# A change to a kernel

A Trainium2 kernel in raw Bass. Each change is traced through the code before it is run; then its result is given, and at the end why.

## The inputs

From the reference program:

~~~python
D_MODEL = 1024
BATCH = 1
SEQ = 256
DEPTH = 2
GRID_W = 64
CTX_LEN = 256
HEAD_DIM = 64
NORM_EPS = 1e-6
POOL_WIDTH = D_MODEL // 4
POOL_WINDOWS = (2, 4, 8, 16)
POOL_GROUP = POOL_WIDTH // 4
GLA_WIDTH = D_MODEL // 4
GLA_DK = 64
GLA_DV = 64
GLA_HEADS = GLA_WIDTH // GLA_DV
GLA_GATE_RANK = 16
GLA_GATE_NORM = 16.0
GLA_CHUNK = 64
ATTN_WIDTH = D_MODEL // 2
ATTN_Q_HEADS = ATTN_WIDTH // HEAD_DIM
ATTN_KV_HEADS = ATTN_Q_HEADS // 4
ATTN_KV_WIDTH = ATTN_KV_HEADS * HEAD_DIM
Q_BLOCK = 128
ROPE_THETA = 10000.0
MLP_HIDDEN = 4 * D_MODEL
IN_SIZES = (POOL_WIDTH,
            GLA_HEADS * GLA_DK, GLA_HEADS * GLA_DK,
            GLA_WIDTH, GLA_WIDTH,
            GLA_GATE_RANK, GLA_GATE_RANK,
            ATTN_WIDTH, ATTN_KV_WIDTH, ATTN_KV_WIDTH)
IN_WIDTH = sum(IN_SIZES)
MIX_WIDTH = POOL_WIDTH + GLA_WIDTH + ATTN_WIDTH
FOX_HEADS = 4
FOX_HEAD_DIM = 64
MOBA_HEADS = 4
MOBA_HEAD_DIM = 64
MOBA_BLOCK = 256
MOBA_TOPK = 3
MOBA_Q_CHUNK = 32
MLA_HEADS = 8
def setup_inputs(seed=0):
    out = dict(first_inputs(seed))
    for name, value in second_inputs(seed + 1).items():
        if name != "x":
            out[name + "_2"] = value
    return out
def setup_inputs(seed=0):
    import zlib
    import numpy as np
    out = dict(_drawn_inputs(seed))
    spreads = {}
    factors = {'g_mix': 3.351,
     's_pool': 3.046,
     'b_gate': 8.0,
     'g_gla': 8.0,
     'g_q': 8.0,
     'g_k': 8.0,
     'g_q_lat_2': 4.394}
    for name, (base, spread) in spreads.items():
        noise = np.random.default_rng([zlib.crc32(name.encode()), seed]).standard_normal(out[name].shape)
        drawn = base * np.exp(spread * noise) if base else spread * noise
        out[name] = __import__('jax').numpy.asarray(drawn.astype(out[name].dtype))
    for name, factor in factors.items():
        out[name] = (out[name] * factor).astype(out[name].dtype)
    return out
~~~

## The kernel

This version passes the check below. Parts that the changes do not touch are left out, as marked.

~~~python
import math
import numpy as np
import concourse.bass as bass
from concourse import mybir
from contextlib import ExitStack
D = 1024
P = 128
KT = D // P
L = 2
S = 256
TS = S // P
MODC = 512
# ... lines 13 to 37 left out
    at, out = 0, {}
# ... lines 39 to 47 left out
    at = sum(BATCHES[:b])
# ... lines 49 to 56 left out
def loads():
# ... lines 58 to 62 left out
    for l in range(L):
# ... lines 64 to 66 left out
        out += [("out1", l, h) for h in range(2)]
# ... lines 68 to 81 left out
    at, out = [0] * NSLOT, {}
# ... lines 83 to 85 left out
    return out
LANDED = landed()
SPLITS = [key for key in PLACE if key not in MODS]
def in1_jobs(l):
    out = []
    for c, (c0, c1) in enumerate(CH1):
        for t in range(4):
            lo, hi = 0, c1 - c0
            if l == L - 1 and t >= 2 and c not in (0, 2):
                continue
            out.append((c, t, lo, hi, "va"[len(out) % 2]))
    return out
def jobs_until(l, c):
    return sum(job[0] < c for job in in1_jobs(l))
def gate_tiles(l, j, behind):
    n = j - jobs_until(l, 1) - behind
    return [n, n + 1] if n in (0, 2) else []
def pairs1(l):
    return [(2 * s + q, hp, 256 * s) for s in range(2 if l < L - 1 else 1) for q in range(TS) for hp in range(4)]
def steps1(l):
    out = []
    for p, pair in enumerate(pairs1(l)):
        if pair[2] == 0:
            out += [[(p, 0)], [(p, 1)]]
        elif p % 2 == 0:
            out += [[(p, 0), (p + 1, 0)], [(p, 1), (p + 1, 1)]]
    return out
def placed(l, p, e):
# ... lines 114 to 120 stand in the diff
AHEAD = 4
STATES = [((2, 3), (3, 2)), ((3, 0), (2, 1)), ((0, 1), (1, 0))]
SCALE2 = {"fox": 1.0, "moba": 0.125, "mla": 96.0 ** -0.5}
def counter():
    seen = {}
    def nth(sem, k=1):
        seen[sem.name] = seen.get(sem.name, 0) + k
        return seen[sem.name]
    return nth
def trunks(nc, a, out):
    f32 = mybir.dt.float32
    f32r = mybir.dt.float32r
    ALU = mybir.AluOpType
    ACT = mybir.ActivationFunctionType
    X_AXIS = mybir.AxisListType.X
    ctx = ExitStack()
    with ctx:
        def sb(name, shape):
            return ctx.enter_context(nc.sbuf_tensor(name, shape, f32))
        def sem(name):
            return ctx.enter_context(nc.semaphore(name))
        base = -(-nc.sbuf_base // 32) * 32
        actT = sb("actT", [P, KT, 512])
        ring = sb("ring", [P, NSLOT, SLOT])
        arena = sb("arena", [P, ARENA])
        actT_r = nc.alloc_sbuf_tensor_at("actT_r", [P, KT, 512], f32r, offset=base)
        ring_r = nc.alloc_sbuf_tensor_at("ring_r", [P, NSLOT, SLOT], f32r, offset=base + 4 * KT * 512)
        arena_r = nc.alloc_sbuf_tensor_at("arena_r", [P, ARENA], f32r, offset=base + 4 * (KT * 512 + NSLOT * SLOT))
# ... lines 149 to 172 left out
        ss = sb("ss", [P, 48])
        rsum = sb("rsum", [P, 8])
        mx = sb("mx", [P, 8])
        nm = sb("nm", [P, 8])
        rinv = sb("rinv", [P, 4])
        def const(name):
            at, n = cons_at[name]
            return cons[:, at:at + n]
        ident = const("ident")
        ones = const("ones")
        gcol = cols[:, 24:88].rearrange("p (w l k) -> p w l k", w=4, l=2)
        spool = cols[:, 88:92].rearrange("p (l g) -> p l g", l=2)
        def carve(start, *shape, buf=arena):
            n = int(np.prod(shape))
            v = buf[:, start:start + n]
            assert start + n <= ARENA, (start, shape)
            if len(shape) == 2:
                v = v.rearrange("p (a b) -> p a b", a=shape[0])
            elif len(shape) == 3:
                v = v.rearrange("p (a b c) -> p a b c", a=shape[0], b=shape[1])
            return v
        xn = carve(0, 4, D)
        u = carve(0, 4, AV)
        V1 = carve(4 * AV, 4, P)
        M = carve(8320, KT, 512)
        mT = carve(8320 + 6 * 512, 2, 512)
        gate1 = t5
        bT = zspare[:, :].rearrange("p (j n) -> p j n", j=4)
# ... lines 201 to 209 stand in the diff
        def features(t):
            at = (AQ, AQ + 256) if t % 2 == 0 else (GK, GQ)
            both, rest_ = u[:, :, at[0]:at[0] + 256], u[:, :, at[1]:at[1] + 256]
            return both, both[:, :, 0:P], both[:, :, P:2 * P], rest_[:, :, 0:P], rest_[:, :, P:2 * P]
        qT = actT[:, 0:4, :]
        kT = actT[:, 4:6, :]
        Pr = actT[:, 6:8, :]
        hid_hi = carve(0, 4, KT, P, buf=arena_r)
        hid_lo, hid_lo_r = carve(4096, 4, KT, P), carve(4096, 4, KT, P, buf=arena_r)
        act_lo, act_lo_r = carve(8320, KT, 512), carve(8320, KT, 512, buf=arena_r)
        act2_lo, act2_lo_r = actT[:, :, S:2 * S], actT_r[:, :, S:2 * S]
        tmpx = params[:, 0:1024].rearrange("p (a n) -> p a n", a=2)
        y2 = params[:, 0:2048].rearrange("p (t n) -> p t n", t=2)
        lat = carve(0, 2, LAT)
        cqT = carve(840, 2, S)
        ckvT = carve(1352, S)
        qa = carve(1608, 8, 66)
        ka = carve(2136, 8, 66)
        qkm = carve(2664, 2, 512)
        qcT = carve(0, 8, S)
        kcT = carve(2048, 8, S)
        vfm = carve(4096, 2, 8, 65)
        qfT = carve(5136, 4, S)
        kfT = carve(6160, 4, S)
        SP = carve(7184, 2, 512)
        ql = carve(8208, 2, 768)
        kc = carve(9744, 2, 768)
        vv = carve(11280, 2, 8, 65)
        lf = carve(12320, 2, 4)
        lft = carve(12328, 2, 4)
# ... lines 240 to 248 left out
        mix_hi2 = [carve(8208, 4, S, buf=arena_r), carve(0, 4, S, buf=arena_r)]
        mix_lo2 = [carve(9232, 4, S, buf=arena_r), carve(1024, 4, S, buf=arena_r)]
        hid2_hi = carve(0, 22, S, buf=arena_r)
        hid2_lo, hid2_lo_r = carve(5632, 22, S), carve(5632, 22, S, buf=arena_r)
# ... lines 253 to 259 left out
        names = """cons_in slot_read par_in ga_in m_filled t5_stored t5_in out_stored
            v_filled v_emptied a_filled a_emptied s_filled s_emptied g_filled g_emptied v_step a_step
            gla_ready ms_ready rstd_ready pool_ready cexp_ready cT_ready sums_ready modT_ready
            x_in gf_in x_ready sq_ready xn_ready zlog_ready la_ready exps_in exps_out qk_ready
            ke_ready AT_ready gexp_ready aq_ready nm_ready mixt_ready hid_ready hsq_ready whi_ready w_ready acth_ready act_ready actp_ready
            fneg_ready flog_ready lf_ready qa_ready lat_ready heads_ready p2_ready sg_ready mixh_ready late_in half_ready gsq_ready p_filled p_emptied rinv_ready high_ready spread_ready""".split()
        (cons_in, slot_read, par_in, ga_in, m_filled, t5_stored, t5_in, out_stored,
         v_filled, v_emptied, a_filled, a_emptied, s_filled, s_emptied, g_filled, g_emptied, v_step, a_step,
         gla_ready, ms_ready, rstd_ready, pool_ready, cexp_ready, cT_ready, sums_ready, modT_ready,
         x_in, gf_in, x_ready, sq_ready, xn_ready, zlog_ready, la_ready, exps_in, exps_out, qk_ready,
# ... lines 270 to 289 left out
        def upper(key):
            if key[0] == "out1" and key[2] == 0:
# ... lines 292 to 331 left out
        def _(sp):
# ... lines 333 to 335 left out
            for key in LOADS:
# ... lines 337 to 372 left out
                elif kind in ("out1", "out2"):
                    w = a["w_out"] if kind == "out1" else a["w_out_2"]
# ... lines 375 to 397 left out
        def _(pe):
# ... lines 399 to 451 left out
            def fill():
                if not due:
                    return
                key = due.pop(0)
                b = next(b for b in range(2 * L + 1) if key in batch(b))
                at = batch(b).index(key)
                through()
                if at == 0 and b > 0:
                    pe.wait_ge(sums_ready, b)
                slot_wait(pe, key)
                w = slot(key).rearrange("p (k n) -> p k n", n=MODC)
                c = cpad[:, 0 if key[0] == "mod1" else 1, :, 30 - 2 * at:62 - 2 * at]
                for i in range(KT):
                    g = 32 * (i % 4)
                    mm(MB[g:g + 32, :], c[:, i, :], w[:, i, :], at == 0 and i < 4,
                       key == batch(b)[-1] and i >= 4, m_filled if i == KT - 1 else None)
            def mod_columns(b):
                n = 2 * len(batch(b))
                pe.wait_ge(sums_ready, b + 1)
                bk, filled = take("v")
                for j in range(4):
                    mm(bk[:, 32 * j:32 * j + n], part_sums[:, b % 2, j * P:(j + 1) * P], const("each32")[:, 0:n],
                       inc=filled if j == 3 else None)
# ... lines 475 to 492 left out
            def beside_in1(l, j):
                if j == jobs_until(l, 1):
# ... lines 495 to 521 left out
            def decays(l):
                b, filled = take("a")
                for t in range(4):
                    for j in range(4):
                        mm(b[:, 4 * t + j:4 * t + j + 1], la[:, t, j * P:(j + 1) * P], const("up16")[:, P - 1:P],
                           inc=filled if t == 3 and j == 3 else None)
                for t in range(4):
                    b, filled = take("a")
                    mm(b[:, 0:256], const("after16"), la[:, t, 0:256])
                    mm(b[:, 256:512], const("before16"), la[:, t, 256:512], inc=filled)
                mark["dec", l] = k["a"] - 4
            def gated_heads(l):
                done("v", mark["job", l, len(in1_jobs(l)) - 1][0])
                done("a", mark["job", l, len(in1_jobs(l)) - 1][1])
                tiles = tiles1(l)
                for col in (GQ, GK):
                    for hp in range(2):
                        b, filled = take("a")
                        for n, t in enumerate(tiles):
                            tr(b[:, t * P:(t + 1) * P], u[:, t, col + P * hp:col + P * (hp + 1)],
                               filled if n == len(tiles) - 1 else None)
                mark["gT", l] = k["a"]
            def states(l):
                pe.wait_ge(ke_ready, nth(ke_ready))
                ke4 = VIEWS1[l][2]
                for pair in STATES:
                    for d, (t, _) in enumerate(pair):
                        b, filled = take("v")
                        for h in range(4):
                            mm(b[64 * (h % 2):64 * (h % 2) + 64, 64 * (h // 2):64 * (h // 2) + 64],
                               ke4[:, t, 256 * d + 64 * h:256 * d + 64 * h + 64],
                               u[:, t, GV + 64 * h:GV + 64 * h + 64], inc=filled if h == 3 else None)
                mark["St", l] = k["v"]
            def logs(l, t):
                b, filled = take("a")
                for d in range(2):
                    for hp in range(2):
                        j = 2 * d + hp
                        mm(b[:, j * P:(j + 1) * P], la[:, t, j * P:(j + 1) * P],
                           const("up16" if d == 0 else "lo16"), inc=filled if j == 3 else None)
                mark["bT", l, t] = k["a"]
            def gated_scores(l, t):
# ... lines 564 to 581 left out
            def gated_values(l, t):
                done("v", mark["St", l])
                pe.wait_ge(AT_ready, nth(AT_ready))
                AT, qi, St = VIEWS1[l][3], VIEWS1[l][4][t % 2], VIEWS1[l][6]
                for par_ in range(2):
                    po = 64 * par_
                    b, filled = take("v")
                    for hp in range(2):
# ... lines 590 to 593 left out
                        for d in dirs:
                            j = 2 * d + hp
                            last = d == dirs[-1]
                            mm(o_, qi[po:po + 64, j, :], St[po:po + 64, t, 64 * j:64 * j + 64], False, last,
                               filled if last and hp == 1 else None)
            def pooling(l):
                n = S if l == L - 1 else 512
                band = par1("band").rearrange("p (t g n) -> p t g n", t=2, g=4)
                for g in range(2):
                    b, filled = take("a")
                    for s in range(n // S):
                        for par_ in range(2):
                            for t in range(2):
                                end = s == n // S - 1 and par_ == 1 and t == 1
                                mm(b[64 * par_:64 * par_ + 64, S * s:S * s + S],
                                   u[:, 2 * s + t, PL + P * g + 64 * par_:PL + P * g + 64 * par_ + 64],
                                   band[:, t, 2 * g + par_, :], t == 0, t == 1, filled if end else None)
                mark["mT", l] = k["a"]
            def pooled(l):
                n = S if l == L - 1 else 512
                done("a", mark["mT", l])
                for g in range(2):
                    b, filled = take("v")
                    mm(b[:, 0:n], par1("wpool").rearrange("p (g n) -> p g n", g=2)[:, g, :], mT[:, g, 0:n],
                       inc=filled)
                mark["pool", l] = k["v"]
            def gated_turned(l, t):
                pe.wait_ge(gla_ready, nth(gla_ready))
                b, filled = take("a")
                for i in range(2):
                    tr(b[:, i * P:(i + 1) * P], u[:, t, PL + i * P:PL + (i + 1) * P], filled if i == 1 else None)
            def scores1(l, i):
                heads = steps1(l)[i]
                b, filled = take("p")
                for n, (p, e) in enumerate(heads):
                    t, hp, k0 = pairs1(l)[p]
                    mm(b[:, 256 * n:256 * n + 512 - k0], qT[64 * e:64 * e + 64, hp, t * P:(t + 1) * P],
                       kT[64 * e:64 * e + 64, hp // 2, k0:512], inc=filled if n == len(heads) - 1 else None)
            def turned1(l, i):
                pe.wait_ge(p_emptied, at1["p"] + i + 1)
                b, filled = take("a")
                for c in range(4):
                    tr(b[:, c * P:(c + 1) * P], Pr[:, i % 2, c * P:(c + 1) * P], filled if c == 3 else None)
                mark["PT", l, i] = k["a"]
            def values1(l, p):
                t, hp, k0 = pairs1(l)[p]
                PT = VIEWS1[l][5]
                done("a", mark["PT", l, placed(l, p, 1)[0]])
                b, filled = take("v")
                n = (512 - k0) // P
                for c in range(n):
                    for e in range(2):
                        i, h = placed(l, p, e)
                        mm(b[64 * e:64 * e + 64, 0:P], V1[:, k0 // P + c, 64 * (hp // 2):64 * (hp // 2) + 64],
                           PT[:, i % 4, (2 * h + c) * P:(2 * h + c + 1) * P], c == 0, c == n - 1)
                pe.wait_ge(rinv_ready, nth(rinv_ready))
                for e in range(2):
                    at = 2 * (p % 2) + e
                    mm(b[64 * e:64 * e + 64, P:2 * P], rinv[:, at:at + 1].broadcast_to([P, 64]), ident,
                       inc=filled if e == 1 else None)
# ... lines 654 to 662 stand in the diff
                done("a", mark["qT", l, 1])
# ... lines 664 to 698 stand in the diff
                for j, (c, t, lo, hi, r) in enumerate(in1_jobs(l)):
                    if c != last_c:
                        last_c, w = c, weights(("in1", l, c))
                    b, filled = take(r)
                    linear(b[:, 0:hi - lo], lambda i: [x[:, i, t * P:(t + 1) * P] for x in (actT_r, act_lo_r)],
# ... lines 704 to 709 stand in the diff
                gate(l, 2, *gates.pop(0))
                for half in range(2):
                    w = weights(("out1", l, half))
                    for t in tiles1(l):
                        b, filled = take("v")
                        linear(b[:, :], lambda i: [x[:, i, t * P:(t + 1) * P] for x in (actT_r, act_lo_r)],
                               lambda i: [x[:, i, :] for x in w], filled, mixed=half + t == 0)
                        if gates:
                            gate(l, 2, *gates.pop(0))
                normed(tiles1(l), 2 * l + 1)
                n = P * len(tiles1(l))
                gates = gates_of(l)
                for q in range(4):
                    for c in (2 * q, 2 * q + 1):
                        w = weights(("up1", l, c))
                        for m in range(4):
                            b, filled = take("va"[m % 2])
                            linear(b[:, 0:n], lambda i: [x[:, i, m * P:(m + 1) * P] for x in w],
                                   lambda i: [x[:, i, 0:n] for x in (actT_r, act_lo_r)], filled)
                            if m % 2 == 1 and gates:
                                gate(l, 5, *gates.pop(0))
                    if l == 0:
                        fill()
                    for half in range(2):
                        w = weights(("down1", l, 2 * q + half))
                        for t in tiles1(l):
                            b, filled = take("v")
                            for i in range(KT):
# ... lines 738 to 741 left out
                    if l == 0:
                        fill()
                through()
            def layer2(l):
                fill()
# ... lines 747 to 829 left out
                fill()
# ... lines 831 to 850 left out
                fill()
# ... lines 852 to 856 left out
                fill()
# ... lines 858 to 865 left out
                for j in range(AHEAD, len(STEPS2) + AHEAD):
# ... lines 867 to 879 left out
                    if j == 12:
                        mod_columns(L + l + 1)
# ... lines 882 to 938 left out
            for _ in range(NFIRST - 1):
                fill()
# ... lines 941 to 943 left out
            fill()
            mod_columns(0)
# ... lines 946 to 950 left out
        def _(dve):
# ... lines 952 to 978 left out
            def mod_columns(b):
                n = len(batch(b))
                bk = filled()
                of = const("bias").rearrange("p (m j) -> p m j", j=4)
                of = of[:, MODS.index(batch(b)[0]):MODS.index(batch(b)[0]) + n, :]
                src = bk[:, 0:128].rearrange("p (j m v) -> p m j v", j=4, v=2)
                for vec in range(2):
                    step(tt(modc[:, b % 2, 0:n, :, vec], src[:, 0:n, :, vec], of, ALU.add),
                         v_emptied if vec == 1 else v_step)
# ... lines 988 to 1005 left out
            def split(keys):
                for key in keys:
                    dve.wait_ge(whi_ready, SPLITS.index(key) + 1)
                    step(tt(lower(key), extent(slot(key), key), upper(key).bitcast(f32), ALU.subtract), w_ready)
            def split_part(key, part):
                if part:
                    dve.wait_ge(whi_ready, SPLITS.index(key) + 1)
                else:
                    dve.wait_ge(half_ready, nth(half_ready))
                ks = slice(4 * part, 4 * part + 4)
                step(tt(lower(key)[:, ks], extent(slot(key), key)[:, ks], upper(key)[:, ks].bitcast(f32), ALU.subtract),
                     w_ready if part else v_step)
# ... lines 1018 to 1073 left out
            def beside_in1(l, j):
                first, k_done = jobs_until(l, 1), jobs_until(l, 2)
# ... lines 1076 to 1082 left out
                for t in gate_tiles(l, j, 3):
                    dve.wait_ge(zlog_ready, nth(zlog_ready))
                    step(tt(la[:, t, :], la[:, t, :], zt[t % 2], ALU.subtract), la_ready if t == 3 else v_step)
# ... lines 1086 to 1090 left out
                t = j - jobs_until(l, 1) - 1
# ... lines 1092 to 1113 left out
            def decays(l):
                ke4 = VIEWS1[l][2]
                for t in range(4):
                    dve.wait_ge(a_emptied, mark["dec", l] + 1 + t)
                    for d in range(2):
                        o = ke4[:, t, 256 * d:256 * (d + 1)]
                        step(tt(o, o, u[:, t, GK:GV], ALU.mult), ke_ready if t == 3 and d == 1 else v_step)
            def states(l):
                St, dec = VIEWS1[l][6], VIEWS1[l][8]
                for n, pair in enumerate(STATES):
                    for d, (t, to) in enumerate(pair):
                        b = filled()
                        for hp in range(2):
                            j = 2 * d + hp
                            o = St[:, to, 64 * j:64 * j + 64]
                            part = b[:, 64 * hp:64 * hp + 64]
                            if n == 0:
                                ins = v.tensor_copy(o, part)
                            else:
                                ins = v.scalar_tensor_tensor(out=o, in0=St[:, t, 64 * j:64 * j + 64],
                                                             scalar=dec[:, 4 * t + j:4 * t + j + 1], in1=part,
                                                             op0=ALU.mult, op1=ALU.add)
                            step(ins, v_emptied if hp == 1 else v_step)
            def differences(l, t):
                dve.wait_ge(a_emptied, mark["bT", l, t])
                qk96, qk64, qk32, qd, kd = features(t)
                for d in range(2):
                    j = slice(2 * d, 2 * d + 2)
                    src = bT[:, j, :]
                    step(tt(qk64[:, j, :], src, bT[:, j, 63 + d:64 + d].broadcast_to([P, 2, P]), ALU.subtract))
                    for dst, n in ((qk32, 64), (qd, 32)):
                        s4 = src.rearrange("p h (b i) -> p h b i", i=n)
                        ref = s4[:, :, :, n // 2 - 1 + d:n // 2 + d].broadcast_to([P, 2, P // n, n])
                        step(tt(dst[:, j, :].rearrange("p h (b i) -> p h b i", i=n), s4, ref, ALU.subtract))
                step(minus_abs(qk96))
                step(v.tensor_scalar(qd, qd, 80.0, -80.0, ALU.min, ALU.max), exps_in)
            def weighted(l, t):
                dve.wait_ge(exps_out, nth(exps_out))
                qgT, kgT, qi = VIEWS1[l][0], VIEWS1[l][1], VIEWS1[l][4][t % 2]
                qk64, qk32, qd, kd = features(t)[1:]
                q, kk = qgT[:, :, t * P:(t + 1) * P], kgT[:, :, t * P:(t + 1) * P]
                for d in range(2):
                    j = slice(2 * d, 2 * d + 2)
                    for dst, src in ((qd, q), (kd, kk), (qi, q)):
# ... lines 1158 to 1198 left out
                o4 = o.rearrange("p (h c) -> p h c", h=4)
                dve.wait_ge(rstd_ready, nth(rstd_ready))
                step(tt(o4, o4, bc(rs[:, 4 * t:4 * t + 4], 2, 64), ALU.mult))
                step(tt(o, o, gate1[:, t, :], ALU.mult), gla_ready)
            def pooled(l):
                n = P * len(tiles1(l))
                for g in range(2):
                    b = filled()
                    step(v.tensor_scalar(M[:, g, 0:n], b[:, 0:n], spool[:, l, g:g + 1], None, ALU.mult), v_emptied)
            def largest1(l, i):
                heads = steps1(l)[i]
                n = nth(p_filled)
                dve.wait_ge(p_filled, n)
                at = 2 * (i % 4)
                x = PB[(n - 1) % 3][:, :].rearrange("p (e n) -> p e n", e=len(heads))
                o = slice(at, at + len(heads))
                step(v.tensor_reduce(mx[:, o], x, X_AXIS, ALU.max))
                step(v.tensor_scalar(nm[:, o], mx[:, o], -0.125, None, ALU.mult), nm_ready)
            def inverse_sums(l, p):
                dve.wait_ge(p_emptied, at1["p"] + placed(l, p, 1)[0] + 1)
                at, to = 2 * (p % 4), 2 * (p % 2)
                step(v.reciprocal(rinv[:, to:to + 2], rsum[:, at:at + 2]), rinv_ready)
            def attended(l, p):
                t, hp, k0 = pairs1(l)[p]
                b = filled()
                dve.wait_ge(spread_ready, nth(spread_ready))
                step(tt(M[:, 4 + hp, t * P:(t + 1) * P], b[:, 0:P], VIEWS1[l][9][:, p % 2, :], ALU.mult), v_emptied)
            def mixer1(l):
# ... lines 1227 to 1243 stand in the diff
                            if t == 0:
                                dve.wait_ge(a_emptied, mark["gT", l])
# ... lines 1246 to 1261 stand in the diff
                        attended(l, p)
                    if i == n - 1:
# ... lines 1264 to 1270 stand in the diff
                    b = filled()
                    step(tt(tmpx[:, t % 2, :], b[:, :], GA[:, t // 2, c], ALU.mult), v_emptied)
                    step(tt(X[:, t, c], X[:, t, c], tmpx[:, t % 2, :], ALU.add), x_ready if behind else v_step)
                    if gates:
                        gate(*gates.pop(0))
                    if behind:
                        behind(t)
                    if late and t == 1:
                        split(late)
            def layer1(l):
                if l == 0:
                    split([("in1", 0, 0)])
                turned([0, 1, 2, 3], act_lo, act_lo_r)
                if l == 0:
                    handed.append(("t5",))
                last_c = -1
                for j, (c, t, lo, hi, r) in enumerate(in1_jobs(l)):
                    if c != last_c and l > 0:
                        split(after(("in1", l, c)))
                    if r == "v":
                        b = filled()
                        c0 = CH1[c][0]
                        if c == 0:
                            step(v.tensor_copy(V1[:, t, :], b[:, AV - c0:hi]))
                            hi = AV - c0
                        step(v.tensor_copy(u[:, t, c0 + lo:c0 + hi], b[:, 0:hi - lo]), v_emptied)
                    beside_in1(l, j)
# ... lines 1298 to 1303 stand in the diff
                n = P * len(tiles1(l))
                modulate(l, 1)
                dve.wait_ge(ga_in, nth(ga_in, 32))
                gates = gates_of(l)
                gate(*gates.pop(0))
                for half in range(2):
                    split(after(("out1", l, half)))
                    residual1(tiles1(l), half, gates, (lambda t: norm_tile(t, 2 * l + 1)) if half else None)
                turned(tiles1(l), act_lo, act_lo_r)
                dve.wait_ge(ga_in, nth(ga_in, 32))
                gates = gates_of(l)
                tiles = slice(0, len(tiles1(l)))
                for q in range(4):
                    for c in (2 * q, 2 * q + 1):
                        if l > 0:
                            split(after(("up1", l, c)))
                        for m in range(4):
                            i = 4 * (c % 2) + m
                            low, high = hid_lo[:, tiles, i, :], hid_hi[:, tiles, i, :]
                            if l == 0 and m == 1:
                                split(after(("up1", l, c)))
                            if m % 2 == 0:
                                b = filled()
                                step(v.tensor_scalar(low, b[:, 0:n].rearrange("p (t n) -> p t n", n=P), 0.0, None,
                                                     ALU.max), v_emptied)
                                step(tt(low, low, low, ALU.mult))
                                step(v.tensor_copy(high, low))
                            else:
# ... lines 1332 to 1337 left out
                    for half in range(2):
                        late = after(("down1", l, 2 * q + half))
                        if l > 0:
                            split(late)
# ... lines 1342 to 1355 left out
            def residual2(keys, behind):
                dve.wait_ge(ga_in, nth(ga_in, 32))
                for half in range(2):
                    c = slice(half * MODC, (half + 1) * MODC)
                    for key in keys[half]:
                        split(after(key))
# ... lines 1362 to 1381 left out
            def layer2(l):
                turned([0, 1], act2_lo, act2_lo_r)
                split(after(("in2", l, 0)))
# ... lines 1385 to 1404 left out
                split(after(("in2", l, 1)))
# ... lines 1406 to 1422 left out
                split(after(("in2", l, 2)))
# ... lines 1424 to 1511 left out
                for j in range(AHEAD, len(STEPS2) + AHEAD):
# ... lines 1513 to 1518 left out
                    if j in (9, 10):
                        split_part(("out2", l, 0), j - 9)
# ... lines 1521 to 1525 left out
                    if j == 12:
                        mod_columns(L + l + 1)
# ... lines 1528 to 1548 left out
                for m in range(F2 // P):
                    if m % 2 == 0:
                        split(after(("up2", l, m // 2)))
# ... lines 1552 to 1578 left out
            mod_columns(0)
# ... lines 1580 to 1585 left out
        def _(act):
# ... lines 1587 to 1639 left out
            def split(keys):
                for key in keys:
                    slot_wait(act, key)
                    i = SPLITS.index(key)
                    if i >= 2:
                        act.wait_ge(slot_read, i - 1)
                    step(f(upper(key), extent(slot(key), key), ACT.Copy), whi_ready)
            def split_part(key, part):
                slot_wait(act, key)
                act.wait_ge(slot_read, SPLITS.index(key) - 1)
                ks = slice(4 * part, 4 * part + 4)
                step(f(upper(key)[:, ks], extent(slot(key), key)[:, ks], ACT.Copy), whi_ready if part else half_ready)
# ... lines 1652 to 1674 left out
            def decays(l):
                ke4, dec = VIEWS1[l][2], VIEWS1[l][8]
                b = filled()
                step(f(dec, b[:, 0:16], ACT.Exp), a_emptied)
                for t in range(4):
                    b = filled()
                    step(f(ke4[:, t, :], b[:, :], ACT.Exp), a_emptied)
            def gated_heads(l):
                n = P * len(tiles1(l))
                for dst, scale in ((VIEWS1[l][0], 0.125), (VIEWS1[l][1], 1.0)):
                    for hp in range(2):
                        b = filled()
                        step(f(dst[:, hp, 0:n], b[:, 0:n], ACT.Copy, scale=scale), a_emptied)
            def logs(l, t):
                b = filled()
                step(f(bT[:, :, :], b[:, :].rearrange("p (j n) -> p j n", j=4), ACT.Copy), a_emptied)
            def exponents(l, t):
                act.wait_ge(exps_in, nth(exps_in))
                qk96, qk64, qk32, qd, kd = features(t)
                step(f(qk96, qk96, ACT.Exp))
                step(f(kd, qd, ACT.Exp, scale=-1.0))
                step(f(qd, qd, ACT.Exp))
                step(f(VIEWS1[l][4][t % 2], bT[:, :, :], ACT.Exp), exps_out)
# ... lines 1698 to 1700 left out
            def pooling(l):
                n = P * len(tiles1(l))
                for g in range(2):
                    b = filled()
                    step(f(mT[:, g, 0:n], b[:, 0:n], ACT.Copy), a_emptied)
            def gated_turned(l, t):
                b = filled()
                step(f(M[:, 2:4, t * P:(t + 1) * P], b[:, 0:256].rearrange("p (k n) -> p k n", k=2), ACT.Copy),
                     a_emptied)
            def exponents1(l, i):
                heads = steps1(l)[i]
                act.wait_ge(nm_ready, nth(nm_ready))
                b, w = PB[(at1["p"] + i) % 3], 512 // len(heads)
                for n, (p, e) in enumerate(heads):
                    at, to = 2 * (i % 4) + n, 2 * (p % 4) + e
                    step(f(Pr[:, i % 2, w * n:w * n + w], b[:, w * n:w * n + w], ACT.Exp, bias=nm[:, at:at + 1],
                           scale=0.125, accum_out=rsum[:, to:to + 1]), p_emptied if n == len(heads) - 1 else a_step)
            def turned1(l, i):
                b = filled()
                if i >= 4:
                    act.wait_ge(v_filled, mark["pv", l, steps1(l)[i - 4][-1][0]])
                step(f(VIEWS1[l][5][:, i % 4, :], b[:, :], ACT.Copy), a_emptied)
            def spread(l, p):
                n = mark["pv", l, p]
                act.wait_ge(v_filled, n)
                step(f(VIEWS1[l][9][:, p % 2, :], VB[(n - 1) % 2][:, P:2 * P], ACT.Copy), spread_ready)
            def mixer1(l):
                n, tiles = len(steps1(l)), tiles1(l)
                at1["p"] = at1.get("p_next", 0)
# ... lines 1730 to 1766 stand in the diff
                        mixed_high(l, range(4, 6))
                    if i == n:
                        mixed_high(l, range(6, 8))
            def layer1(l):
                n = P * len(tiles1(l))
                if l == 0:
                    squared([0, 1, 2, 3], 0)
                    split([("in1", 0, 0)])
                    sums(0)
                normed([0, 1, 2, 3], 2 * l)
                last_c = -1
                for j, (c, t, lo, hi, r) in enumerate(in1_jobs(l)):
                    if c != last_c and l > 0:
                        split(after(("in1", l, c)))
                    if r == "a":
                        b = filled()
                        c0 = CH1[c][0]
                        if c == 0:
                            step(f(V1[:, t, :], b[:, AV - c0:hi], ACT.Copy))
                            hi = AV - c0
                        step(f(u[:, t, c0 + lo:c0 + hi], b[:, 0:hi - lo], ACT.Copy), a_emptied)
                    beside_in1(l, j)
# ... lines 1789 to 1794 stand in the diff
                if l == L - 1:
                    act.dma_start(gf, a["g_final"].partition_broadcast(P)).then_inc(gf_in, 16)
                for half in range(2):
                    split(after(("out1", l, half)))
                normed(tiles1(l), 2 * l + 1)
                tiles = slice(0, len(tiles1(l)))
                for q in range(4):
                    for c in (2 * q, 2 * q + 1):
                        split(after(("up1", l, c)))
                        for m in (1, 3):
                            i = 4 * (c % 2) + m
                            b = filled()
                            low = hid_lo[:, tiles, i, :]
                            step(f(low, b[:, 0:n].rearrange("p (t n) -> p t n", n=P), ACT.Relu), a_emptied)
                            step(f(low, low, ACT.Square))
                            step(f(hid_hi[:, tiles, i, :], low, ACT.Copy), hsq_ready)
                    for half in range(2):
                        split(after(("down1", l, 2 * q + half)))
            def layer2(l):
                normed([0, 1], 2 * (L + l))
                split(after(("in2", l, 0)))
                b = filled()
                step(f(lat[:, 1, :], b[:, 0:LAT], ACT.Copy), a_emptied)
                split(after(("in2", l, 1)))
                act.wait_ge(fneg_ready, nth(fneg_ready))
                softplus(lft[:, :, :], flog_ready)
                b = filled()
                step(f(qa[:, 4:8, 0:64], b[:, 0:256].rearrange("p (h c) -> p h c", h=4), ACT.Copy, scale=0.125))
                step(f(ka[:, 4:8, 0:64], b[:, 256:512].rearrange("p (h c) -> p h c", h=4), ACT.Copy), a_emptied)
                split(after(("in2", l, 2)))
# ... lines 1825 to 1864 left out
                for j in range(AHEAD, len(STEPS2) + AHEAD):
# ... lines 1866 to 1872 left out
                    if j in (8, 9):
                        split_part(("out2", l, 0), j - 8)
# ... lines 1875 to 1895 left out
                split(after(("out2", l, 0)))
                high_latents(1, filled())
                squares2(l, 0, 0)
                split(after(("out2", l, 1)))
# ... lines 1900 to 1903 left out
                for m in range(F2 // P):
                    if m % 2 == 0:
                        split(after(("up2", l, m // 2)))
                    b = filled("s")
                    step(f(sg2[:, m % 2, :], b[:, 0:S], ACT.Tanh, scale=0.5), sg_ready)
                for c in range(2 * len(HC2)):
                    split(after(("down2", l, c)))
# ... lines 1911 to 2000 left out
    at, n = offsets(CONST)[0]["bias"]
# ... lines 2002 to 2045 left out
~~~

## The check

Each version is built for the chip and then run in the instruction-level simulator with its race detector on. The run must end, and the outputs must be finite and agree with the reference within bounds. A version can fail by a data race, a semaphore race, a deadlock, NaN or inf, wrong values, a read of memory that it has not written, or a refusal by the build. The simulator fills memory that was never written with NaN and refuses most reads of bytes that still belong to an earlier tile. The race detector takes semaphore waits and drains, with what follows from them, as order. Queue order serves between TensorE's matmuls and transposes, except in the row-tile case below; on another engine it does not order a compute instruction's write after an earlier compute instruction's read, whatever the distance. It also counts as data races, when nothing orders them, two engines on one PSUM bank and 32-partition quadrant, reads included; two matmuls from different row tiles of one tiling mode into one bank and quadrant; and two Pool instructions in which different Q7 cores both read or both write the same 16 partitions, the cores being counted from each operand's start partition. A wait on an engine's compute instruction covers its earlier compute instructions. Most reads of SBUF or PSUM bytes last written under another tensor's name are refused, padding included.

## Change 1, to the kernel above

~~~diff
--- before.py
+++ after.py
@@ -114,7 +114,8 @@
     return next((i, heads.index((p, e))) for i, heads in enumerate(steps1(l)) if (p, e) in heads)
 def ended(l, i):
     return [p for p in range(len(pairs1(l))) if placed(l, p, 1)[0] == i]
-WEIGHTED1, FILLS1, SUMS1 = [[2, 6, 10, 14], [2, 6]], [range(6, 22), range(3, 15)], [22, 11]
+WEIGHTED1, FILLS1 = [[1, 6, 11, 16], [1, 7]], [range(0, 14), range(0, 10)]
+SUMS1, HALVES1 = [17, 12], [20, 12]
 STEPS2 = [(kind, part[0], part[1]) for kind in ("fox", "moba")
           for part in (((0, 1, 2, 3), 0), ((0, 1), 1), ((2, 3), 1))]
 STEPS2 += [("mla", (0, 1, 2, 3), 0), ("mla", (4, 5, 6, 7), 0)] + [("mla", (h, h + 1), 1) for h in (0, 2, 4, 6)]
@@ -201,9 +202,8 @@
         def mixer_views(l):
             own = SPLITS.index(("out1", l, 1)) % 2
             at, rest_at = WHI + SLOT * own, WHI + SLOT * (1 - own)
-            ke4 = carve(at + 2048, 4, 512)
             qi = [carve(rest_at + 3072, 4, P), carve(at + 2560, 4, P)]
-            return (carve(at, 2, 512), carve(at + 1024, 2, 512), ke4, carve(at + 2048, 4, P), qi,
+            return (carve(at, 2, 512), carve(at + 1024, 2, 512), carve(rest_at, 4, 512), carve(at + 2048, 4, P), qi,
                     carve(rest_at, 4, 512), carve(rest_at + 2048, 4, 256), carve(rest_at + 3584, 4, 32),
                     carve(rest_at + 3712, 16), carve(rest_at + 3728, 2, P))
         VIEWS1 = [mixer_views(l) for l in range(L)]
@@ -654,9 +654,10 @@
                 mark["pv", l, p] = k["v"]
             def mixer1(l):
                 n, tiles = len(steps1(l)), tiles1(l)
-                pe.wait_ge(la_ready, nth(la_ready))
                 logs(l, 0)
+                states(l)
                 heads(l)
+                gated_heads(l)
                 done("s", k["s"])
                 done("g", k["g"])
                 at1["p"] = k["p"]
@@ -664,35 +665,34 @@
                 done("v", mark["qT", l, 3])
                 scores1(l, 0)
                 scores1(l, 1)
-                gated_heads(l)
+                fill()
+                fill()
                 for i in range(n + 1):
                     if i + 2 < n:
                         scores1(l, i + 2)
-                    if i == 0:
-                        decays(l)
                     if i == 1:
                         pooling(l)
                     if i == 2:
-                        states(l)
                         pooled(l)
-                    for t in tiles:
-                        w = WEIGHTED1[l][t]
-                        if i == w + 1:
-                            gated_scores(l, t)
-                            if t + 1 in tiles:
-                                logs(l, t + 1)
-                        if i == w + 3:
-                            gated_values(l, t)
-                        if i == w + 5:
-                            gated_turned(l, t)
+                    if i in FILLS1[l]:
+                        fill()
                     if i < n:
                         turned1(l, i)
                     for p in ended(l, i - 1):
                         values1(l, p)
-                    if i in FILLS1[l]:
-                        fill()
+                    for t in tiles:
+                        w = WEIGHTED1[l][t]
+                        if i == w:
+                            if t + 1 in tiles:
+                                logs(l, t + 1)
+                            gated_scores(l, t)
+                        if i == w + 1:
+                            gated_values(l, t)
+                        if i == w + 3:
+                            gated_turned(l, t)
+                    if i == n - 3:
+                        mod_columns(l + 1)
                 done("p", k["p"])
-                mod_columns(l + 1)
             def layer1(l):
                 normed([0, 1, 2, 3], 2 * l)
                 last_c, w = -1, None
@@ -704,6 +704,9 @@
                            lambda i: [x[:, i, lo:hi] for x in w], filled)
                     mark["job", l, j] = k["v"], k["a"]
                     beside_in1(l, j)
+                    if j == jobs_until(l, 4):
+                        pe.wait_ge(la_ready, nth(la_ready))
+                        decays(l)
                 through()
                 mixer1(l)
                 gates = gates_of(l)
@@ -1227,17 +1230,13 @@
                 n, tiles = len(steps1(l)), tiles1(l)
                 at1["p"] = at1.get("p_next", 0)
                 at1["p_next"] = at1["p"] + n
+                states(l)
                 heads(l)
+                largest1(l, 0)
                 differences(l, 0)
-                largest1(l, 0)
                 for i in range(n + 1):
                     if i + 1 < n:
                         largest1(l, i + 1)
-                    if i == 1:
-                        decays(l)
-                    if i == 2:
-                        states(l)
-                        pooled(l)
                     for t in tiles:
                         w = WEIGHTED1[l][t]
                         if i == w:
@@ -1246,16 +1245,20 @@
                             weighted(l, t)
                         if i == w + 1:
                             masked(l, t)
-                        if i == w + 2 and t + 1 in tiles:
-                            differences(l, t + 1)
-                        if i == w + 3:
+                            if t + 1 in tiles:
+                                differences(l, t + 1)
+                        if i == w + 2:
                             if t == 0:
                                 gate_values(l)
                             gated_out(l, t)
-                        if i == w + 4:
+                        if i == w + 3:
                             gated_norm(l, t)
-                    if i == n - 4:
-                        split([("out1", l, 0)])
+                    if i == 2:
+                        pooled(l)
+                    if i == n - 2:
+                        mod_columns(l + 1)
+                    if i - HALVES1[l] in (1, 2):
+                        split_part(("out1", l, 0), i - HALVES1[l] - 1)
                     for p in ended(l, i):
                         inverse_sums(l, p)
                     for p in ended(l, i - 1):
@@ -1264,7 +1267,6 @@
                         mixed_rest(l, range(0, 4))
                     if i == n:
                         mixed_rest(l, range(4, 8))
-                mod_columns(l + 1)
             def residual1(tiles, half, gates, behind=None, late=None):
                 c = slice(half * MODC, (half + 1) * MODC)
                 for t in tiles:
@@ -1298,6 +1300,8 @@
                     if c != last_c and l == 0:
                         split(after(("in1", l, c)))
                     last_c = c
+                    if j == jobs_until(l, 4) + 1:
+                        decays(l)
                 mixer1(l)
                 if l == L - 1:
                     handed.append(("t5load",))
@@ -1730,37 +1734,35 @@
                 at1["p_next"] = at1["p"] + n
                 logs(l, 0)
                 heads(l)
+                gated_heads(l)
                 exponents1(l, 0)
-                gated_heads(l)
                 exponents(l, 0)
                 for i in range(n + 1):
                     if i + 1 < n:
                         exponents1(l, i + 1)
-                    if i == 0:
-                        decays(l)
-                    if i == 1:
-                        pooling(l)
                     for t in tiles:
                         w = WEIGHTED1[l][t]
                         if i == w + 1 and t + 1 in tiles:
                             logs(l, t + 1)
-                        if i == w + 5:
+                        if i == w + 4:
                             gated_turned(l, t)
+                    if i == 1:
+                        pooling(l)
                     if i < n:
                         turned1(l, i)
                     for p in ended(l, i - 1):
                         spread(l, p)
-                    for t in tiles[1:]:
-                        if i == WEIGHTED1[l][t] - 2:
-                            exponents(l, t)
+                    for t in tiles[:-1]:
+                        if i == WEIGHTED1[l][t] + 2:
+                            exponents(l, t + 1)
                     if i == 2:
                         gates1(l)
                     if i == WEIGHTED1[l][-1]:
                         gate_loads(2 * l)
                     if i == SUMS1[l]:
                         sums(l + 1)
-                    if i == n - 5:
-                        split([("out1", l, 0)])
+                    if i - HALVES1[l] in (0, 1):
+                        split_part(("out1", l, 0), i - HALVES1[l])
                     if i == n - 2:
                         mixed_high(l, range(0, 4))
                     if i == n - 1:
@@ -1789,6 +1791,8 @@
                     if c != last_c and l == 0:
                         split(after(("in1", l, c)))
                     last_c = c
+                    if j == jobs_until(l, 4):
+                        decays(l)
                 nth(s_filled, 5)
                 nth(s_emptied, 5)
                 mixer1(l)
~~~

### Trace

1. Hunks in order.
 - Constants: `WEIGHTED1` [[1,6,11,16],[1,7]]; `FILLS1` range(0,14), range(0,10); `SUMS1` [17,12]; new `HALVES1` [20,12].
 - `mixer_views`: `ke4` moves from `at + 2048` to `rest_at`, under `PT`.
 - PE mixer: `la_ready` wait and `decays` leave; `states` and `gated_heads` come before scores; two fills precede the loop; gated work goes after `values1`; `mod_columns` moves to i == n-3.
 - PE `layer1`: `la_ready` wait and `decays` at job `jobs_until(l, 4)`.
 - DVE mixer: `states` first, gated stages one step earlier, `mod_columns` at n-2, `split_part` for out1. DVE `layer1`: `decays` one job later.
 - ACT mixer: reordered, `split_part`. ACT `layer1`: `decays` at the same job as PE.

2. Step counts. Layer 0 has 16 pairs: 8 give 16 single steps, 8 give 8 double steps, so n = 24. Layer 1 has n = 16. `jobs_until(l,4)` is 16 for layer 0 and 4+2+4+2 = 12 for layer 1. With width 2080 and at most 512 columns a chunk, a fifth chunk exists, so job 17 and job 13 exist for the DVE. `mark["dec", l]` is therefore set and read.

3. Does `decays` see complete inputs? `la_ready` comes from the DVE at `gate_tiles(l, j, 3)` with n = 2, that is j = 4+3+2 = 9, before 12 and 16. The wait is taken once a layer, as before. DVE `decays` reads `u[:, t, GK:GV]`. `in1_jobs` keeps all four tiles only for chunks 0 and 2 in the last layer, which points to chunk 2 for keys and values; `CH1` itself is left out. The ACT-written tiles are older than the `a_emptied` count on which the DVE waits, so they are covered.

4. Ring "a" there: PE takes job 15, then 1+4 banks, then job 17. ACT empties job 15, `dec` and four `ke4` tiles, then job 17. Same order. `mark["dec"] = k["a"] - 4` names the `dec` bank, and the DVE waits for that +1+t, the four exponentials. Job 16 is "v" and job 17 is "a" (12 and 13 likewise), so the DVE at job 17 waits only for ACT's job-16 work. No cycle.

5. May `ke4` be written while chunk 4 is still multiplying? `own` is the parity of out1 half 1. Going back in `SPLITS`, out1 half 0 is rest parity, in1 chunk 4 is own and chunk 3 is rest. ACT writes `rest_at` after a PE fill that follows chunk 4's first job, hence after all reads of chunk 3, and chunk 4's high half sits in own. The old place would have collided; the new one does not. In floats, `ke4` covers rest+0..2048, `St` 2048..3072, `qi[0]` 3072..3584, `dec` 3712..3728: disjoint. All 4 x 512 of `ke4` are rewritten under the `arena` name before being read.

6. `PT` overlays `ke4`. PE reads `ke4` in `states`, before `turned1(l,0)`; ACT writes `PT` only after `turned1`'s filled bank, later on PE. The overlay is ordered. `states` waits `ke_ready`, and its DVE half reads `dec` after the DVE's own `a_emptied` waits.

7. Ring "a" in the mixer. PE: logs(0), heads, gated_heads 4; i=1: pooling 2, turned1(1), logs(1); i=2: turned1(2). ACT: logs(0), heads, gated_heads; i=1: pooling, turned1(1); i=2: logs(1), turned1(2). Equal. PE `gated_turned(0)` follows turned1(4), and ACT takes it at i=5 before turned1(5). The last is PE i=19, ACT i=20; layer 1 has 10 and 11. Equal.

8. Ring "v". PE: states 6, heads; i=2: pooled 2, values1(0), gated_values 2. DVE: states, heads; i=2: pooled, attended(0); i=3: gated_out. `mod_columns`: PE at 21 after values of ended(20), DVE at 22 before attended of ended(21); layer 1 has 13 and 14. Equal. The bank of `gated_scores` is left out; if it is "v", PE i=1 and DVE `masked` at i=2, ahead of `pooled`, still match.

9. Deadlock at i=2? PE stops in `gated_values` for `AT_ready`. The DVE at i=2 needs scores1(3), issued at PE i=1, then `masked(0)`; next, `differences(1)` needs ACT `logs(1)`, whose bank PE filled at i=1. ACT's `exponents1(3)` needs `largest1(3)`, already issued by the DVE. The second `gated_values` bank needs attended(0), which needs ACT `spread` at i=2. All progress. PE at i=4 waits `gla_ready` from DVE i=4, which needs of PE's work nothing later than the scores from i=3.

10. `bT` is one buffer, and PE now issues `logs(t+1)` ahead of `gated_scores(t)`. The old chain `exps_out`, weighted, gated_scores, logs is gone. What orders ACT's overwrite after `exponents(t)` read `bT`? ACT at i=w+1 first runs `exponents1(l, w+2)`, waiting `nm_ready` from `largest1(w+2)`. The DVE issues that after `weighted(t)`, which holds `dve.wait_ge(exps_out, ...)`. That wait covers ACT's read and also the DVE's `differences(t)` reads.

11. `features(1)` overwrites GK/GQ in place at DVE i=2. `gated_heads` and the DVE key multiply are earlier, and the `a_emptied` wait on `mark["bT", l, 1]` puts the PE reads behind. `features(0)` overwrites AQ; the DVE has passed `largest1(0)`, whose scores PE issued after the head transposes. `qi[0]` is rewritten at ACT i=8, after `gated_values(0)` at i=2. `mT` overlays `M[:, 6:8]`, first written at DVE i=6 for hp=2, after `pooled`.

12. Fills: 2+14 = 16 and 2+10 = 12, equal to the old 16 and 12. Sums at 17 and 12 follow the last fills at 13 and 9. PE `mod_columns` at 21 and 13 waits on `sums_ready` from ACT 17 and 12; ACT's i=12 needs PE only up to i=12. The SP wait lines are left out, so whether an early fill can stall on a load is not shown.

13. `split_part`: ACT 20,21 and DVE 21,22 (12,13 and 13,14). The DVE takes `half_ready` for part 0 and `whi_ready` for part 1; `w_ready` and `whi_ready` still rise once. The target of `upper` for this key is left out. Were it in `u`, ACT's last `gated_turned` at 20 or 11 precedes the write at 20 or 12, as the old 19 and 19, 11 and 11 did.

14. `gate_values` comes at DVE i=3, after ACT `gates1` at the end of i=2. Its wait is left out; if it has one, ACT i=2 asks nothing of DVE i=3.

15. Weighing: bank orders match, counts match, and the overlays are ordered. The riskiest new access is ACT's `bT` overwrite in `logs(t+1)`, closed by the `nm_ready` wait in `exponents1` behind `weighted`'s `exps_out` wait. What remains is unseen: the `gate_values` wait, the load order and `upper` for out1. The forecast is a pass.

Verdict before the run: it passes the check (chance of passing: 73 in 100).

### Result

The version deadlocked.

~~~text
DeadlockException: Deadlock detected!
simulate(): machine quiescent with 6 timeline(s) still parked — deadlock:
  Core 0: PE waits for ACT, ACT waits for PE.
  Core 0: PE is stuck at I-4798 (EventSemaphore, just before kernel.py:414): sums_ready (Sem124) is 2 and must be >= 3. ACT I-15980 (Activation, kernel.py:1602) would add 1, but comes 38 instructions after I-15917, where ACT is stuck; 2 more instructions would add to it.
  Core 0: ACT is stuck at I-15917 (EventSemaphore, just before kernel.py:1602): a_filled (Sem110) is 112 and must be >= 113. PE I-4812 (Matmult, kernel.py:422) would add 1, but comes 13 instructions after I-4798, where PE is stuck; 104 more instructions would add to it.
  Core 0: DVE is stuck at I-12774 (EventSemaphore, just before kernel.py:969): v_filled (Sem108) is 153 and must be >= 154. PE I-4825 (Matmult, kernel.py:414) would add 1, but comes 24 instructions after I-4798, where PE is stuck; 150 more instructions would add to it.
  Core 0: SP is stuck at I-200 (DMACopy, kernel.py:367): m_filled (Sem104) is 36 and must be >= 37. PE I-4806 (Matmult, kernel.py:414) would add 1, but comes 8 instructions after I-4798, where PE is stuck; 11 more instructions would add to it.
  Core 0: PL is stuck at I-17246 (TensorTensor, kernel.py:1941): ms_ready (Sem119) is 19 and must be >= 20. DVE I-12856 (TensorScalarPtr, kernel.py:1189) would add 1, but comes 46 instructions after I-12774, where DVE is stuck; 28 more instructions would add to it.
~~~

## Trying a fix

PE is stuck in `fill` for mixer layer 1: 36 fills are complete, the next increment of `m_filled` comes eight matmuls later, and the first key of a batch runs `pe.wait_ge(sums_ready, b)`, here with b = 3. ACT raises `sums_ready` from 2 to 3 in `sums(2)`, at i = `SUMS1[1]` = 12, but is parked in an earlier `turned1` at `a_filled` 113. PE fills that bank only after the blocked fill. The batch sizes are left out. They are likely 4, 16 and 16, with eight of batch 2's fills in layer 0's MLP and eight in this mixer. Two fills ahead of the loop and those at i = 0 to 5 make eight, so the one at i = 6 opens batch 3. The changed `FILLS1` and `SUMS1` set this off. A repair has to put `sums(2)` between these fills: ACT i = 5 keeps the early fills. Layer 0 got through, so its 17 stays.

~~~diff
--- before.py
+++ after.py
@@ -116,5 +116,5 @@
     return [p for p in range(len(pairs1(l))) if placed(l, p, 1)[0] == i]
 WEIGHTED1, FILLS1 = [[1, 6, 11, 16], [1, 7]], [range(0, 14), range(0, 10)]
-SUMS1, HALVES1 = [17, 12], [20, 12]
+SUMS1, HALVES1 = [17, 5], [20, 12]
 STEPS2 = [(kind, part[0], part[1]) for kind in ("fox", "moba")
           for part in (((0, 1, 2, 3), 0), ((0, 1), 1), ((2, 3), 1))]
~~~

ACT i = 5 needs PE fills only through i = 5, which stand before `turned1(l, 5)`. PE's fill at i = 6 then finds `sums_ready` at 3, and `mod_columns(2)` at i = 13 still follows. `part_sums` slot 0 last served batch 0, long read. The main risk is the inferred batch boundary: one fill earlier could deadlock again. A later race in layer 1 that the deadlock hid is also possible. A pass is more likely than not. Chance of passing: 77 in 100.

The patched version passed the check.

The run confirms that `sums(2)` at ACT i = 5 ends the cycle in the simulator; the patched version was not run on a chip. It cures the fault and keeps every moved hunk, giving up only the late place of `sums(2)`. The message fixes where batch 3 opens: after 36 fills. How those 36 divide into batches, and that the blocked fill is the one at i = 6, were inferred about left-out lines, and the pass does not fix them exactly. Another place is `FILLS1[1]`: keep 12 and hold batch 3's fills back to i = 13, untested.

## Why change 1 failed

The rule is in `fill` itself: the first key of a batch must find the sums of the batch before it. ACT must therefore be able to reach those sums using only banks that PE fills before that key. Before the change the constants protected this: `range(3, 15)` gave eight fills by i = 10, and sums came at 11. A chip would hang too: the Trainium skill on hangs lists an unsatisfiable set of semaphore waits as a cause.

The trace in hindsight. Step 12 went wrong. It totals the fills, states "Sums at 17 and 12 follow the last fills at 13 and 9", and tests `sums_ready` only for `mod_columns`. It took for granted that all twelve layer-1 fills could precede `sums(2)`, though `fill` itself waits on `sums_ready`.

The old constants bounded the batch, given that `sums` needs its batch complete. ACT ran `sums(2)` at i = 11. PE's `turned1(l, 13)` needs `exponents1(l, 13)`, which ACT issues at i = 12, so PE could make at most the fills at i = 3..12 first, ten. Batch 3 therefore opens by the eleventh fill, which the change puts at i = 8 or before, while `sums` moved later, to 12. That was enough to reject the change without the batch sizes.

Step 15's "counts match" is true, but equal totals say nothing about where a batch opens. Its claim that only the `gate_values` wait, the load order and `upper` remained unseen leaves out the printed wait in `fill`, which had not been walked. The load order, which step 12 left as the open risk, was not the cause: the patched version passed with the loads and the fills where the change had put them.

To carry over. When producer steps move earlier or the step that drains them moves later, walk each producer's own wait at every batch boundary, using the old placement to bound the batch, instead of comparing totals.
